# Reordering at the phase joins: the first query projection and PSUM bank layout of the stick-breaking phase, the place of the sum of squares in the gate phase, and vector-engine order in the last head pair

A Trainium2 kernel in raw Bass, reviewed for correctness before it was run.

## The reference

~~~python
import jax, jax.numpy as jnp
from jax import lax
import numpy as np
D_MODEL = 1024
BATCH = 1
SEQ = 512
DEPTH = 2
DEC_BATCH = 8
DEC_SEQ = 16
PAST_LEN = 128
CHUNK = 64
QBLOCK = 128
PLE_DIM = 256
H_RET = 8
DK_RET = D_MODEL // H_RET
DV_RET = 2 * DK_RET
RET_QK = H_RET * DK_RET
RET_V = H_RET * DV_RET
RET_IN = 2 * RET_QK + 2 * RET_V
H_SB = 16
HD_SB = D_MODEL // H_SB
D_FF = 2816
N_RET_LAYERS = (DEPTH + 1) // 2
N_SB_LAYERS = DEPTH // 2
ROPE_BASE = 10000.0
EPS = 1e-6
GN_EPS = 1e-5
kernel_name = 'retnet_stickbreaking_macaron_stream_step'
F32 = jnp.float32
def rmsnorm(x, g):
    xf = x.astype(F32)
    y = xf * lax.rsqrt(jnp.mean(xf * xf, axis=-1, keepdims=True) + EPS)
    return (y * g.astype(F32)).astype(x.dtype)
def half_swiglu(x, g, w_gu, w_down):
    h = rmsnorm(x, g) @ w_gu
    a, b = jnp.split(h, 2, axis=-1)
    return x + 0.5 * ((jax.nn.silu(a) * b) @ w_down)
def ple_add(x, p_i, g, w_gate, w_proj):
    gate = jax.nn.sigmoid((rmsnorm(x, g) @ w_gate).astype(F32))
    return x + (gate * (p_i @ w_proj).astype(F32)).astype(x.dtype)
def rotary(x, pos):
    half = x.shape[-1] // 2
    freqs = ROPE_BASE ** (-jnp.arange(half, dtype=F32) / half)
    ang = pos.astype(F32)[:, None] * freqs[None, :]
    cos = jnp.cos(ang)[None, :, None, :]
    sin = jnp.sin(ang)[None, :, None, :]
    xf = x.astype(F32)
    x1, x2 = xf[..., :half], xf[..., half:]
    return jnp.concatenate([x1 * cos - x2 * sin, x1 * sin + x2 * cos], axis=-1)
def retention_scan(q, k, v, s0):
    B, L, H, DK = q.shape
    DV = v.shape[-1]
    C = min(CHUNK, L)
    nc = L // C
    log_g = jnp.log1p(-(2.0 ** (-5.0 - jnp.arange(H, dtype=F32))))
    idx = jnp.arange(C, dtype=F32)
    rel = idx[:, None] - idx[None, :]
    decay_in = jnp.where(rel[None] >= 0, jnp.exp(jnp.maximum(rel, 0.0)[None] * log_g[:, None, None]), 0.0)
    decay_q = jnp.exp((idx + 1.0)[:, None] * log_g[None, :])
    decay_k = jnp.exp((C - 1.0 - idx)[:, None] * log_g[None, :])
    decay_c = jnp.exp(C * log_g)
    def to_chunks(t):
        return t.reshape(B, nc, C, H, t.shape[-1]).swapaxes(0, 1)
    def step(s, inp):
        qi, ki, vi = inp
        scores = jnp.einsum('bnhd,bmhd->bhnm', qi, ki) * decay_in[None]
        o = (jnp.einsum('bhnm,bmhe->bnhe', scores, vi)
             + jnp.einsum('bnhd,bhde->bnhe', qi, s) * decay_q[None, :, :, None])
        s = (decay_c[None, :, None, None] * s
             + jnp.einsum('bmhd,bmhe->bhde', ki * decay_k[None, :, :, None], vi))
        return s, o
    s_final, o = lax.scan(step, s0.astype(F32), (to_chunks(q), to_chunks(k), to_chunks(v)))
    return o.swapaxes(0, 1).reshape(B, L, H, DV), s_final
def retention_mixer(xn, pos, s0, w_in, w_out):
    B, L, _ = xn.shape
    proj = xn @ w_in
    q = proj[..., :RET_QK].reshape(B, L, H_RET, DK_RET)
    k = proj[..., RET_QK:2 * RET_QK].reshape(B, L, H_RET, DK_RET)
    v = proj[..., 2 * RET_QK:2 * RET_QK + RET_V].reshape(B, L, H_RET, DV_RET).astype(F32)
    g = proj[..., 2 * RET_QK + RET_V:].astype(F32)
    q = rotary(q, pos)
    k = rotary(k, pos) * (DK_RET ** -0.5)
    o, s_new = retention_scan(q, k, v, s0)
    mu = jnp.mean(o, axis=-1, keepdims=True)
    var = jnp.mean(jnp.square(o - mu), axis=-1, keepdims=True)
    o = (o - mu) * lax.rsqrt(var + GN_EPS)
    y = (jax.nn.silu(g) * o.reshape(B, L, RET_V)).astype(xn.dtype) @ w_out
    return y, s_new
def sb_project(xn, w_qkv):
    B, L, _ = xn.shape
    qkv = (xn @ w_qkv).reshape(B, L, 3, H_SB, HD_SB)
    return qkv[:, :, 0], qkv[:, :, 1], qkv[:, :, 2]
def sb_block(q, k, v, q_pos, k_pos):
    z = jnp.einsum('bqhd,bkhd->bhqk', q.astype(F32), k.astype(F32)) * (HD_SB ** -0.5)
    valid = (k_pos[None, :] < q_pos[:, None])[None, None]
    log_1m = jnp.where(valid, jax.nn.log_sigmoid(-z), 0.0)
    log_a = jax.nn.log_sigmoid(z) + lax.cumsum(log_1m, axis=3, reverse=True) - log_1m
    a = jnp.where(valid, jnp.exp(log_a), 0.0)
    return jnp.einsum('bhqk,bkhd->bqhd', a, v.astype(F32)).astype(q.dtype)
def sb_prompt(q, k, v):
    B, S, H, D = q.shape
    nb = S // QBLOCK
    pos = jnp.arange(S)
    qb = q.reshape(B, nb, QBLOCK, H, D).swapaxes(0, 1)
    pb = pos.reshape(nb, QBLOCK)
    ob = lax.map(lambda args: sb_block(args[0], k, v, args[1], pos), (qb, pb))
    return ob.swapaxes(0, 1).reshape(B, S, H, D)
def setup_inputs(seed: int = 0) -> dict:
    key = jax.random.key(seed)
    ks = jax.random.split(key, 24)
    def nrm(k, shape, scale):
        return jax.random.normal(k, shape, F32) * scale
    def gain(k, shape):
        return 1.0 + 0.02 * jax.random.normal(k, shape, F32)
    return {
        'x_prompt': nrm(ks[0], (BATCH, SEQ, D_MODEL), 1.0),
        'x_sample': nrm(ks[1], (DEC_BATCH, DEC_SEQ, D_MODEL), 1.0),
        'p_prompt': nrm(ks[2], (DEPTH, BATCH, SEQ, PLE_DIM), 1.0),
        'p_sample': nrm(ks[3], (DEPTH, DEC_BATCH, DEC_SEQ, PLE_DIM), 1.0),
        'state_ret': nrm(ks[4], (N_RET_LAYERS, DEC_BATCH, H_RET, DK_RET, DV_RET), 0.5),
        'cache_sb_k': nrm(ks[5], (N_SB_LAYERS, DEC_BATCH, PAST_LEN, H_SB, HD_SB), 1.0),
        'cache_sb_v': nrm(ks[6], (N_SB_LAYERS, DEC_BATCH, PAST_LEN, H_SB, HD_SB), 1.0),
        'norm_ffn_a': gain(ks[7], (DEPTH, D_MODEL)),
        'w_ffn_a_gu': nrm(ks[8], (DEPTH, D_MODEL, 2 * D_FF), D_MODEL ** -0.5),
        'w_ffn_a_down': nrm(ks[9], (DEPTH, D_FF, D_MODEL), D_FF ** -0.5),
        'norm_mix': gain(ks[10], (DEPTH, D_MODEL)),
        'ret_w_in': nrm(ks[11], (N_RET_LAYERS, D_MODEL, RET_IN), D_MODEL ** -0.5),
        'ret_w_out': nrm(ks[12], (N_RET_LAYERS, RET_V, D_MODEL), RET_V ** -0.5),
        'sb_w_qkv': nrm(ks[13], (N_SB_LAYERS, D_MODEL, 3 * H_SB * HD_SB), D_MODEL ** -0.5),
        'sb_w_out': nrm(ks[14], (N_SB_LAYERS, H_SB * HD_SB, D_MODEL), (H_SB * HD_SB) ** -0.5),
        'norm_ffn_b': gain(ks[15], (DEPTH, D_MODEL)),
        'w_ffn_b_gu': nrm(ks[16], (DEPTH, D_MODEL, 2 * D_FF), D_MODEL ** -0.5),
        'w_ffn_b_down': nrm(ks[17], (DEPTH, D_FF, D_MODEL), D_FF ** -0.5),
        'norm_ple': gain(ks[18], (DEPTH, D_MODEL)),
        'ple_w_gate': nrm(ks[19], (DEPTH, D_MODEL, D_MODEL), D_MODEL ** -0.5),
        'ple_w_proj': nrm(ks[20], (DEPTH, PLE_DIM, D_MODEL), PLE_DIM ** -0.5),
        'norm_final': gain(ks[21], (D_MODEL,)),
    }
def reference(x_prompt, x_sample, p_prompt, p_sample, state_ret, cache_sb_k, cache_sb_v,
              norm_ffn_a, w_ffn_a_gu, w_ffn_a_down, norm_mix, ret_w_in, ret_w_out,
              sb_w_qkv, sb_w_out, norm_ffn_b, w_ffn_b_gu, w_ffn_b_down,
              norm_ple, ple_w_gate, ple_w_proj, norm_final):
    Bp, Sp, _ = x_prompt.shape
    Ls = x_sample.shape[1]
    past = cache_sb_k.shape[2]
    pos_p = jnp.arange(Sp)
    pos_s = past + jnp.arange(Ls)
    k_pos_s = jnp.arange(past + Ls)
    hp, hs = x_prompt, x_sample
    ret_p, ret_s, kp_l, vp_l, ks_l, vs_l = [], [], [], [], [], []
    for i in range(DEPTH):
        j = i // 2
        hp = half_swiglu(hp, norm_ffn_a[i], w_ffn_a_gu[i], w_ffn_a_down[i])
        hs = half_swiglu(hs, norm_ffn_a[i], w_ffn_a_gu[i], w_ffn_a_down[i])
        xn_p = rmsnorm(hp, norm_mix[i])
        xn_s = rmsnorm(hs, norm_mix[i])
        if i % 2 == 0:
            s0 = jnp.zeros((Bp, H_RET, DK_RET, DV_RET), F32)
            yp, sp = retention_mixer(xn_p, pos_p, s0, ret_w_in[j], ret_w_out[j])
            ys, ss = retention_mixer(xn_s, pos_s, state_ret[j], ret_w_in[j], ret_w_out[j])
            ret_p.append(sp)
            ret_s.append(ss)
        else:
            qp, kp, vp = sb_project(xn_p, sb_w_qkv[j])
            op = sb_prompt(qp, kp, vp)
            yp = op.reshape(Bp, Sp, H_SB * HD_SB) @ sb_w_out[j]
            qs, kn, vn = sb_project(xn_s, sb_w_qkv[j])
            k_all = jnp.concatenate([cache_sb_k[j].astype(kn.dtype), kn], axis=1)
            v_all = jnp.concatenate([cache_sb_v[j].astype(vn.dtype), vn], axis=1)
            os_ = sb_block(qs, k_all, v_all, pos_s, k_pos_s)
            ys = os_.reshape(os_.shape[0], Ls, H_SB * HD_SB) @ sb_w_out[j]
            kp_l.append(kp)
            vp_l.append(vp)
            ks_l.append(kn)
            vs_l.append(vn)
        hp = hp + yp.astype(hp.dtype)
        hs = hs + ys.astype(hs.dtype)
        hp = half_swiglu(hp, norm_ffn_b[i], w_ffn_b_gu[i], w_ffn_b_down[i])
        hs = half_swiglu(hs, norm_ffn_b[i], w_ffn_b_gu[i], w_ffn_b_down[i])
        hp = ple_add(hp, p_prompt[i], norm_ple[i], ple_w_gate[i], ple_w_proj[i])
        hs = ple_add(hs, p_sample[i], norm_ple[i], ple_w_gate[i], ple_w_proj[i])
    y_prompt = rmsnorm(hp, norm_final)
    y_sample = rmsnorm(hs, norm_final)
    state_ret_prompt = jnp.stack(ret_p)
    state_ret_sample = jnp.stack(ret_s)
    sb_k_prompt = jnp.stack(kp_l)
    sb_v_prompt = jnp.stack(vp_l)
    sb_k_sample = jnp.stack(ks_l)
    sb_v_sample = jnp.stack(vs_l)
    return (y_prompt, y_sample, state_ret_prompt, state_ret_sample,
            sb_k_prompt, sb_v_prompt, sb_k_sample, sb_v_sample)
_drawn_inputs = setup_inputs
def setup_inputs(seed=0):
    import zlib
    import numpy as np
    out = dict(_drawn_inputs(seed))
    spreads = {}
    factors = {'norm_ffn_a': 4.548,
     'norm_ffn_b': 6.433,
     'norm_ple': 64.0,
     'norm_final': 7.512,
     'cache_sb_k': 8.0,
     'cache_sb_v': 4.305}
    for name, (base, spread) in spreads.items():
        noise = np.random.default_rng([zlib.crc32(name.encode()), seed]).standard_normal(out[name].shape)
        drawn = base * np.exp(spread * noise) if base else spread * noise
        out[name] = __import__('jax').numpy.asarray(drawn.astype(out[name].dtype))
    for name, factor in factors.items():
        out[name] = (out[name] * factor).astype(out[name].dtype)
    return out
~~~

## The kernel before

This version passed the check below.

Parts that the change does not touch are left out, as marked.

~~~python
import math
from concourse import mybir
from contextlib import ExitStack
P = 128
D = 1024
KT = D // P
SEQ, STREAMS, STEP = 512, 8, 16
TOK = SEQ + STREAMS * STEP
TT = TOK // P
HALF = TOK // 2
H_RET, DV = 8, 256
H_SB, HD = 16, 64
PAIRS = H_SB * HD // P
D_FF = 2816
PIECES = (4, 6, 6, 6)
assert sum(PIECES) * P == D_FF
FFN_SLOTS = sum(2 * nf + KT for nf in PIECES)
PLAIN = 4
FAST = (0,) + PIECES[1:]
assert PIECES[0] == PLAIN
LAST = len(PIECES) - 1
SEVEN_DOWN = (1, 2)
B11, T1, B21, T2, T3, B22, T4 = range(7)
JOBS = [FAST[n] + KT // 2 * (n in SEVEN_DOWN) for n in range(len(PIECES))]
PIECE_AT = [2 * sum(PIECES[:n]) + KT * n for n in range(len(PIECES))]
N_FAST = sum(JOBS)
BLK = 4 * P
RET_SLOTS, SB_SLOTS, PLE_SLOTS = 64, 32, 10
N_SLOTS = 4 * FFN_SLOTS + RET_SLOTS + SB_SLOTS + 2 * PLE_SLOTS
CREDIT = 4
EPS, GN_EPS = 1e-6, 1e-5
LN_SHIFT = -40
ZC = 1536
ZB = {(0, 0): (0, 0), (0, 1): (0, 512), (0, 3): (0, 896), (0, 2): (0, 1024), (1, 2): (0, 1280),
      (1, 0): (1, 0), (1, 1): (1, 512), (1, 3): (1, 896)}
ZW = [SEQ - P * _b for _b in range(4)]
Z_PAST, Z_NEW = 1024, 1280
RET_PRE = ["q0", "k0"]
RET_BODY = []
# ... lines 40 to 42 left out
RET_LAST = [u for u in RET_BODY if u not in ("g11", "Q0", "SS10", "SS11", "TO10", "TO11", "K0")]
RET_LAST += ["g11", "TO10", "TO11", "SS10", "SS11"] + [f"w{d}" for d in range(KT)]
RET_BODY += [f"w{d}" for d in range(KT)]
RET_SHIFT = -len(RET_BODY) % 4
RET_STEPS = H_RET // 2
def ret_bank(o, uses, use):
    return (o + uses.index(use) + RET_SHIFT * (use[0] == "w" and uses is RET_BODY)) % 4
RET_FILLS = len(RET_PRE) + (RET_STEPS - 1) * len(RET_BODY) + len(RET_LAST)
def ret_slot(use, last=False):
    own = ["q0", "k0", "V0", "U0", "g00", "g01", "q1", "k1", "V1", "U1", "g10", "g11"] + ["Q0", "K0"] * (not last)
    return len(own) + int(use[1]) // 2 if use[0] == "w" else own.index(use)
def _sb_order():
    def proj(n, r):
        return [(n, r, h) for h in range(2)]
    def out(n, first):
        return [("w", n, d, h) for d in range(first, first + 4) for h in range(2)]
    order = proj("q", 0) + proj("k", 0) + proj("v", 0) + [("T", 0), ("ZA", 0), ("ZB", 0)]
    for r in range(1, PAIRS - 1):
        a = r - 1
        order += proj("q", r) + proj("k", r) + [("v", r, 0), ("RA", a), ("RB", a), ("v", r, 1)]
        order += [("S", a), ("T", r), ("A", a), ("ZA", r), ("ZB", r)]
        order += {2: out(0, 0), 3: out(0, 4), 4: out(1, 0)}.get(r, [])
    r, a = PAIRS - 1, PAIRS - 2
    order += proj("q", r) + proj("k", r) + [("RA", a), ("RB", a)] + out(1, 4) + [("S", a), ("A", a), ("ZA", r), ("ZB", r)]
    order += out(2, 0) + proj("v", r) + [("RA", r), ("RB", r)] + out(2, 4) + [("T", r), ("S", r), ("A", r)]
    return order + [("y", d) for d in range(KT)]
SB_ORDER = _sb_order()
SB_FILL = {use: n + 1 for n, use in enumerate(SB_ORDER)}
SB_FREE, _n = {}, 0
# ... lines 72 to 74 left out
SB_FILLS, SB_UNITS = len(SB_ORDER), _n
SB_SLOT, _at = {}, []
for _use in SB_ORDER:
    if _use[0] in "qkvwy":
        _key = _use[:2] if _use[0] in "qkv" else (_use[0], _use[1] if _use[0] == "w" else 0, _use[-2 if _use[0] == "w" else 1] // 4)
        if _key not in _at:
            _at.append(_key)
        SB_SLOT[_use] = _at.index(_key)
SB_STREAM = _at
assert len(SB_STREAM) == SB_SLOTS
def sb_banks(use):
    if use[0] in "ZR" or use[0][0] in "ZR":
        return tuple(range(2, 8))
    if use[0] in "qkv":
        return (2 * "qkv".index(use[0]) + use[2] if use[1] == 0 else use[2],)
    if use[0] == "w":
        return (use[3],)
    if use[0] == "y":
        u = (1, 2, 3, 0)[use[1] % 4]
        return (2 * u, 2 * u + 1)
    return {"T": (0, 1) if use[1] == 0 else (5, 6), "S": (7,), "A": (0,)}[use[0]]
def sb_before(use):
    at = SB_ORDER.index(use)
    users = [u for u in SB_ORDER[:at] if u[0][0] not in "ZR" and set(sb_banks(u)) & set(sb_banks(use))]
    return max([SB_FREE[u] for u in users], default=-1)
PLE_USES = [("p", _d) for _d in range(KT)] + [("g", _d) for _d in range(KT)]
def ple_slot(kind, d):
    return d // 4 if kind == "p" else 2 + d
PAD = {"ret": 1, "sb": 1}
class At:
    def __init__(self, phases):
        self.of = []
        n = fill = unit = fed = g = ple = fast = 0
        for i, ph in enumerate(phases):
            self.of.append(dict(i=i, kind=ph, n=n, fill=fill, unit=unit, fed=fed, g=g, ple=ple, fast=fast, norm=i,
                                ss=3 if ph == "sb" else unit % 4,
                                last=i == len(phases) - 1,
                                split_p=ph == "ffn" and phases[i + 1:i + 2] == ["ple"],
                                ss_after=int(not i or phases[i - 1] in ("ple", "sb")),
# ... lines 114 to 122 left out
def trunk(nc, phases, xT, pT, gains, wst, ones_d, ident_d, negtri_d, cs_d, dec_d, rmask_d, smask_d, gpow_d,
          bmask_d, bcap_d, st_d, kc_d, vc_d, y_o, stp_o, sts_o, k_o, v_o):
    F, R = mybir.dt.float32, mybir.dt.float32r
    ALU, ACT = mybir.AluOpType, mybir.ActivationFunctionType
# ... lines 127 to 129 left out
    with ctx:
        def sb(name, shape, dt=F, on=ctx):
            return on.enter_context(nc.sbuf_tensor(name, shape, dt))
# ... lines 133 to 215 left out
        ps = ctx.enter_context(nc.psum_tensor("ps", [P, 8, 512], F))
        def sem(name):
            return ctx.enter_context(nc.semaphore(name))
# ... lines 219 to 385 left out
        def _(pe):
# ... lines 387 to 419 left out
            def ffn(c):
# ... lines 421 to 424 left out
                def by_quarters(m):
                    p, u = (c["n"] + m) % 2, (c["unit"] + 1 + m) % 4
                    for n, (kh, h) in enumerate(((0, 0), (1, 0), (1, 1), (0, 1))):
# ... lines 428 to 435 left out
                        last.then_inc(s_read if n < 3 else s_fill, 1)
                def product(d, n, out, start, blocks=None):
                    at = {1: 4, 2: 5, 3: 3, 4: 2, 5: 0, 6: 1, 7: 6}[n]
                    wh, wl = w_block(w_hi, wx_hi, at, d["width"]), w_block(w_lo, wx_lo, at, d["width"])
# ... lines 440 to 451 left out
                def split_up_to(operand):
                    order = ("T1", "T3", "T2", "B11", "B21", "B22", "T4")
                    pe.wait_ge(s_tlo, CREDIT + 7 * (c["g"] // sum(PIECES)) + order.index(operand) + 1)
                def third(d):
                    pe.wait_ge(s_wlo, CREDIT + c["n"] + d["m"] + 2)
                    if d["kind"] == "gu":
                        pe.wait_ge(s_snap3, CREDIT + d["e"] + 1)
                        product(d, 3, d["y"], False).then_inc(s_prod[3], 1)
                    else:
                        pe.wait_ge(s_glo, CREDIT + d["f"] + 1)
                        pe.wait_ge(s_snap2, CREDIT + d["q"] + 1)
                        product(d, 3, d["z"], False).then_inc(s_prod[3], 1)
                def fourth(d):
                    pe.wait_ge(s_c22, CREDIT + d["q"] + 1)
                    product(d, 4, d["x"], False).then_inc(s_fill, 2)
                def winograd(piece):
                    for old, d, _ in jobs_of(c, piece):
                        start_of = piece == 1 and d["kind"] == "gu" and d["first"]
                        after_start = piece == 1 and old and old["kind"] == "gu" and old["first"]
                        first_down = d["kind"] == "dn" and d["first"]
                        def second(blocks=None):
                            pe.wait_ge(s_lo12, CREDIT + d["q"] + 1)
                            if start_of:
# ... lines 475 to 477 left out
                        def fifth():
                            pe.wait_ge(s_lo56, CREDIT + d["q"] + 1)
                            product(d, 5, d["y"], True).then_inc(s_prod[5], 1)
                        def sixth(blocks=None):
                            pe.wait_ge(s_lo56, CREDIT + d["q"] + 1)
                            pe.wait_ge(s_snap1, CREDIT + d["q"] + 1)
# ... lines 484 to 493 left out
                        if start_of:
                            split_up_to("B11")
                        product(d, 1, d["x"], True).then_inc(s_prod[1], 1)
                        if first_down:
                            fifth()
# ... lines 499 to 518 left out
                        pe.wait_ge(s_snap2, CREDIT + d["q"] + 1)
                        product(d, 7, d["x"], False).then_inc(s_prod[7], 1)
                    if piece == LAST:
                        third(d)
# ... lines 523 to 558 left out
                            project(c, m + d, 0, 0, (c["unit"] + 1 + m + d) % 4, [(k, k) for k in range(nf)],
                                    tiles(g_hi), tiles(g_lo))
                    if nf_at != LAST:
                        m += KT
                        continue
                    for j in range(KT):
                        step(m + j, 0, 0)
                        project(c, m + j, 0, 0, (c["unit"] + 1 + m + j) % 4, [(k, k) for k in range(nf)],
                                tiles(g_hi), tiles(g_lo), ready if j == 0 else None)
                    m += KT
            def ple(c):
                for n, (kind, d) in enumerate(PLE_USES):
                    unit = c["unit"] + 1 + n
                    slot = ple_slot(kind, d)
                    pe.wait_ge(s_wlo, CREDIT + c["n"] + slot + 1)
                    pe.wait_ge(s_free, CREDIT + free_before(c, unit))
                    if kind == "g":
                        project(c, slot, 0, 0, unit % 4, [(k, k) for k in range(KT)], x_hi, x_lo,
                                fed(c) if d == 0 else None, s_mid if d == KT - 1 else None)
                    else:
                        pe.wait_ge(s_plo, CREDIT + c["ple"] + 1)
                        t = d % 4
                        project(c, slot, 0, 0, unit % 4, [(2 * t, 0), (2 * t + 1, 1)], p_hi, p_lo)
                        if d == 2:
                            sum_squares(c)
            def ret(c):
                o = c["unit"] + 1 + len(RET_PRE)
                for use in RET_PRE:
                    unit, slot = c["unit"] + 1 + RET_PRE.index(use), ret_slot(use)
                    pe.wait_ge(s_free, CREDIT + free_before(c, unit))
                    pe.wait_ge(s_wlo, CREDIT + c["n"] + slot + 1)
                    project(c, slot, 0, 0, unit % 4, [(k, k) for k in range(KT)], x_hi, x_lo,
                            fed(c) if use == "q0" else None)
                    if use == "q0":
                        sum_squares(c)
                pe.wait_ge(s_rstd, CREDIT + 3 * (c["norm"] + 1))
# ... lines 595 to 615 left out
                def body(i, uses):
                    for idx, use in enumerate(uses):
# ... lines 618 to 653 left out
                        elif use[:2] == "KV":
                            pe.wait_ge(s_free, CREDIT + o + uses.index(f"SC{hh}") + len(RET_BODY) * i + 1)
                            for t in range(4):
                                last = nc.tensor.matmul(f[:, t * DV:(t + 1) * DV], kn[:, t, :], vn[:, t, :],
# ... lines 658 to 684 left out
                        elif use[:2] == "TO":
                            j = int(use[3])
                            pe.wait_ge(s_free, CREDIT + o + uses.index(f"OP{hh}") + len(RET_BODY) * i + 1)
                            for t in range(TT):
                                last = nc.tensor.transpose(f[:, t * P:(t + 1) * P],
# ... lines 690 to 695 left out
            def stick(c):
# ... lines 697 to 703 left out
                def projection(use):
                    kind, n, half = use[0], use[1], use[-1]
                    slot = SB_SLOT[use]
                    p = (c["n"] + slot) % 2
                    if half == 0:
                        pe.wait_ge(s_wlo, CREDIT + c["n"] + slot + 1)
                    if kind == "w":
                        released(("A", 2 * n + 1))
                        blocks = [(2 * (use[2] % 4) + k, 2 * (n % 2) + k) for k in range(2)]
                    else:
                        blocks = [(k, k) for k in range(KT)]
                    hi, lo = (y_hi, y_lo) if kind == "w" else (x_hi, x_lo)
                    cols = slice(HALF * half, HALF * (half + 1))
                    for n, (wb, xb) in enumerate(blocks):
                        if use == ("q", 0, 0):
                            pe.wait_ge(s_xlo, CREDIT + c["fed"] + n + 1)
                        wh, wl = w_hi[:, p, wb * P:(wb + 1) * P], w_lo[:, p, wb * P:(wb + 1) * P]
                        for q, (a, b) in enumerate(((wh, hi), (wh, lo), (wl, hi))):
                            last = nc.tensor.matmul(ps[:, sb_banks(use)[0], 0:HALF], a, b[:, xb, cols],
                                                    start=n == 0 and q == 0, stop=n == len(blocks) - 1 and q == 2)
                    last.then_inc(s_fill, 1)
                    if use == ("q", 0, 1):
                        sum_squares(c)
                def by_token(r):
                    released(("v", r, 1))
                    if r == PAIRS - 1:
                        pe.wait_ge(s_att, CREDIT + 2 * r + 2)
                    bank = sb_banks(("T", r))[0]
                    f = ps[:, bank:bank + 2, :].rearrange("p b c -> p (b c)")
                    for k in range(TT):
                        last = nc.tensor.transpose(f[:, k * P:(k + 1) * P], bvt[:, k * P:(k + 1) * P], ident[:])
                    last.then_inc(s_fill, 1)
                def first_logits(r):
                    par = r % 2
                    released(("k", r, 1))
                    z, z1 = zf(0), zf(1)
                    logits(z, par, 0, 2, ZB[0, 2][1], True).then_inc(s_row, 1)
                    logits(z1, par, 1, 4, Z_NEW + P, True).then_inc(s_row, 1)
                    for b in (0, 1, 3):
# ... lines 743 to 745 left out
                    logits(z1, par, 0, 4, Z_NEW, False)
                    logits(z, par, 1, 2, ZB[1, 2][1], False).then_inc(s_fill, 1)
                def past_logits(r):
                    par = r % 2
# ... lines 750 to 798 left out
                    u = sb_banks(("y", d))[0] // 2
                    slot = SB_SLOT["y", d]
                    p = (c["n"] + slot) % 2
                    for k in tiles:
                        w = slice((2 * (d % 4) + k) * P, (2 * (d % 4) + k + 1) * P)
                        last = mm3(acc(u), w_hi[:, p, w], w_lo[:, p, w], y_hi[:, 2 + k, :], y_lo[:, 2 + k, :],
                                   k == 0, k == 1)
                    if 1 in tiles:
                        last.then_inc(s_fill, 1)
                for use in SB_ORDER:
                    kind = use[0]
                    before = sb_before(use)
                    if kind[0] != "R" and kind != "ZB":
                        pe.wait_ge(s_free, CREDIT + c["unit"] + (1 + before if before >= 0 else 0))
                    if kind in "qkvw":
                        projection(use)
                    elif kind == "y":
                        d = use[1]
                        if d % 4 == 0:
                            pe.wait_ge(s_wlo, CREDIT + c["n"] + SB_SLOT[use] + 1)
                        if d == 0:
                            released(("A", PAIRS - 2))
                            pe.wait_ge(s_att, CREDIT + 2 * PAIRS)
                            last_out(0, (0,))
                            last_out(1, (0,))
# ... lines 824 to 833 left out
            pe.wait_ge(s_free, CREDIT + at.end["unit"] - 3)
            pe.wait_ge(s_ssum, CREDIT + at.end["fed"] + KT - 1)
            for h in range(2):
                nc.tensor.matmul(acc(u)[:, h, :], ones[:], ssum[:, half(h)], start=True, stop=False)
# ... lines 838 to 842 left out
        def _(act):
            for s in (s_snap1, s_snap2, s_snap3, s_ghi2, s_hi1, s_hi12, s_hi56, s_thi, s_whi, s_xhi, s_sq, s_root, s_silu, s_sig, s_gate, s_tri, s_ghi, s_phi, s_ohi, s_swap,
                      s_stp, s_sts, s_groot, s_yhi, s_soft, s_lhi, s_att):
                act.sem_inc(s, CREDIT)
            def split_hi(c, m, i, per, fill):
                cols = next_cols(c, m)
                if cols is None:
# ... lines 850 to 852 left out
                act.wait_ge(s_fill, CREDIT + fill)
                nc.scalar.activation(w_hi[:, (c["n"] + m) % 2, 0:cols], raw[:, r, 0:cols], ACT.Copy).then_inc(s_whi, 1)
            def feed_hi(norm, d):
                nc.scalar.activation(x_hi[:, d, :], x[:, d, :], ACT.Copy,
                                     scale=gain[:, norm, d:d + 1]).then_inc(s_xhi, 1)
            def square(c_fed, norm, d, s, value):
                act.wait_ge(s, CREDIT + value)
                act.wait_ge(s_ssum, CREDIT + c_fed + d - 1)
                nc.scalar.activation(sq[:, d % 2, :], x[:, d, :], ACT.Square).then_inc(s_sq, 1)
            def feed(c_fed, norm, d, s, value):
                act.wait_ge(s, CREDIT + value)
                feed_hi(norm, d)
                square(c_fed, norm, d, s, value)
            def log_tables():
                nc.scalar.preload_act_table_set("natural_log_exp_and_others")
            def root(c):
                act.wait_ge(s_free, CREDIT + c["unit"] + 1)
                nc.scalar.activation(scr[:, 1, :], scr[:, 0, :], ACT.Ln, scale=2.0 ** LN_SHIFT).then_inc(s_root, 1)
                act.wait_ge(s_root, CREDIT + 2 * c["norm"] + 1)
                nc.scalar.activation(scr[:, 2, :], scr[:, 1, :], ACT.Exp, bias=unshift[:],
                                     scale=-0.5).then_inc(s_root, 1)
            def ffn(c):
                if c["mixed"] == "ret":
                    act.wait_ge(s_stp_kept, CREDIT + H_RET)
                    act.wait_ge(s_sts_out, 32 * H_RET)
                if c["mixed"] == "sb":
                    act.wait_ge(s_k_kept, CREDIT + PAIRS)
                    act.wait_ge(s_v_kept, CREDIT + PAIRS)
                m = 0
# ... lines 882 to 1011 left out
                for nf_at, nf in enumerate(PIECES):
# ... lines 1013 to 1050 left out
                    for d in range(KT):
# ... lines 1052 to 1058 left out
                        split_hi(c, m + d, 0, 0, c["fill"] + m + d + 1)
                        if nf_at == LAST:
                            feed(c["fed"] + KT, c["norm"] + 1, d, s_free, o + m + d + 1)
                            if c["split_p"] and d == 4:
                                act.wait_ge(s_p, 16 * (c["ple"] + 1))
                                nc.scalar.activation(p_hi[:], p_raw[:], ACT.Copy).then_inc(s_phi, 1)
                    m += KT
            def ple(c):
                to = (at.end["fed"], 8) if c["last"] else (c["fed"] + KT, c["norm"] + 1)
                def updated(d):
                    return KT * c["ple"] + d + 1
                log_tables()
                root(c)
                for d in (3, KT - 1):
                    split_hi(c, ple_slot("p", d), 0, 0, c["fill"] + d + 1)
                for d in range(KT):
                    n = KT + d
                    early = d == KT - 1 and not c["last"]
                    if early:
                        act.wait_ge(s_mid, CREDIT + c["ple"] + 1)
                        act.wait_ge(s_xup, CREDIT + updated(KT // 2 - 1))
                        for k in range(KT // 2):
                            feed_hi(to[1], k)
                        act.wait_ge(s_fill, CREDIT + c["fill"] + n + 1)
                        act.wait_ge(s_xup, CREDIT + updated(KT - 2))
                        for k in range(KT // 2, KT - 2):
                            feed_hi(to[1], k)
# ... lines 1086 to 1397 left out
        def _(dve):
# ... lines 1399 to 1435 left out
            def ffn(c):
# ... lines 1437 to 1649 left out
                for nf_at, nf in enumerate(PIECES):
                    gbase = c["g"] + sum(PIECES[:nf_at])
                    if nf_at == 0:
# ... lines 1653 to 1657 left out
                        for j in range(2 * PLAIN):
# ... lines 1659 to 1663 left out
                            if j % 2 == 0:
                                dve.wait_ge(s_glo, CREDIT + f - 1)
                                tt(halves(t), acc(u), halves(rstd[:]), ALU.mult).then_inc(s_free, 1)
                                if j >= 2:
                                    split_lo(c, j, 0, 0)
                                dve.wait_ge(s_silu, CREDIT + f + 1)
                                tt(scr[:, 2 + k, :], scr[:, 2 + k, :], rstd[:], ALU.mult).then_inc(s_sr, 1)
                            else:
                                if j == 2 * PLAIN - 1:
                                    split_lo(c, j, 0, 0)
                                dve.wait_ge(s_sr, CREDIT + f + 1)
                                tt(halves(t), acc(u), halves(scr[:, 2 + k, :]), ALU.mult).then_inc(s_free, 1)
                                if 2 <= j < 2 * PLAIN - 1:
                                    split_lo(c, j, 0, 0)
# ... lines 1678 to 1698 left out
                    for d in range(KT):
                        u = (o + m + d) % 4
                        dve.wait_ge(s_fill, CREDIT + c["fill"] + m + d + 1)
                        xd = halves(x[:, d, :])
                        stt(out=xd, in0=acc(u), scalar=0.5, in1=xd, op0=ALU.mult, op1=ALU.add).then_inc(s_free, 1)
                        if nf_at == LAST or d < KT - 2:
                            split_lo(c, m + d, 0, 0)
                        if nf_at == 0 and d < 5:
                            t_low((6, 1, 2, 3, 4)[d], 3 + d)
                        if nf_at == LAST:
                            feed_lo(c["fed"] + KT, c["norm"] + 1, d)
                            if c["split_p"] and d == 4:
                                dve.wait_ge(s_phi, CREDIT + c["ple"] + 1)
                                tt(p_lo[:], p_raw[:], p_hi[:].bitcast(F), ALU.subtract).then_inc(s_plo, 1)
                        elif d == KT - 4:
                            first = fast_pairs(c, nf_at + 1)[0]
                            s1_s2(first)
                            s3(first)
                        elif d == KT - 3:
                            lo12(first)
                            s4(first)
                            lo7(first)
                        elif d == KT - 2:
                            lo56(first)
                    m += KT
            def ple(c):
                def filled(n):
                    dve.wait_ge(s_fill, CREDIT + c["fill"] + n + 1)
                    return acc((c["unit"] + 1 + n) % 4)
                to = (c["fed"] + KT, c["norm"] + 1)
                mean_square(c)
                for d in range(KT):
                    nc.vector.tensor_copy(halves(proj[:, d, :]), filled(d)).then_inc(s_free, 1)
                    if d == 2:
                        one_over_root(c)
                    if d % 4 == 3:
                        split_lo(c, ple_slot("p", d), 0, 0)
                for d in range(KT):
                    n, count = KT + d, KT * c["ple"] + d
                    if d == KT - 1 and c["last"]:
                        dve.wait_ge(s_sig, CREDIT + count - 1)
                        gate = filled(n)
                        for h in range(2):
                            tt(scr[:, 1, half(h)], gate[:, h, :], rstd[:, half(h)], ALU.mult).then_inc(s_end_v, 1)
                        for h in range(2):
                            dve.wait_ge(s_end_a, 1 + h)
                            tt(scr[:, 3, half(h)], scr[:, 3, half(h)], proj[:, d, half(h)], ALU.mult).then_inc(s_end_v, 1)
                        for h in range(2):
                            dve.wait_ge(s_end_v, 3 + h)
                            tt(x[:, d, half(h)], x[:, d, half(h)], scr[:, 3, half(h)], ALU.add).then_inc(s_end_v, 1)
                        continue
                    early = d == KT - 1 and not c["last"]
# ... lines 1751 to 1761 left out
                    t = scr[:, 2 + d % 2, :]
                    tt(t, t, proj[:, d, :], ALU.mult).then_inc(s_gated, 1)
                    dve.wait_ge(s_gated, CREDIT + count + 1)
                    tt(x[:, d, :], x[:, d, :], t, ALU.add).then_inc(s_xup, 1)
                    if early:
                        for k in range(KT - 2, KT):
                            feed_lo(*to, k)
                        split_lo(c, ple_slot("g", d), 0, 0)
            def ret(c):
                o = c["unit"] + 1 + len(RET_PRE)
                n_u = len(RET_BODY)
                def rot(n, h, part, fill, free, between=None):
                    out = (qf, kf)[n]
                    dve.wait_ge(s_fill, CREDIT + fill)
                    dve.wait_ge(s_rd, CREDIT + 2 * h + n + 1)
                    tt(halves(scr[:, 0, :]), acc(part), halves(rd[:, n, :]), ALU.mult).then_inc(s_free, 1)
                    if between is not None:
                        between()
# ... lines 1780 to 1783 left out
                    dve.wait_ge(s_rt, CREDIT + 4 * h + 2 * n + 2)
                    tt(out[:], out[:], scr[:, 1, :], ALU.add).then_inc(s_rot, 1)
                def body(i, uses):
                    last = uses is RET_LAST
# ... lines 1788 to 1809 left out
                    def states(hh):
                        for half in range(2):
                            use = f"SS{hh}{half}"
                            dve.wait_ge(s_fill, CREDIT + fill(use))
                            s4 = s0[:, 4 * half:4 * half + 4, :].rearrange("p s c -> p (s c)")
                            tt(s4, s4, flat(u(use)), ALU.add).then_inc(s_free, 1)
                    for hh in range(2):
                        h = 2 * i + hh
# ... lines 1818 to 1834 left out
                        def gate(j):
                            use = f"g{hh}{j}"
                            dve.wait_ge(s_fill, CREDIT + fill(use))
                            tt(halves(sg[:, j, :]), acc(u(use)), halves(rstd[:]), ALU.mult).then_inc(s_free, 1)
                            if not (late and j):
                                split(use)
# ... lines 1841 to 1845 left out
                        for t in range(1, 4):
                            dve.wait_ge(s_kvs, CREDIT + 3 * h + t)
                            tt(sp_[:, t, :], kv[:, t * DV:(t + 1) * DV], sp_[:, t - 1, :],
                               ALU.add).then_inc(s_kvs if t < 3 else s_free, 1)
                        if not late:
                            gate(1)
# ... lines 1852 to 1864 left out
                        dve.wait_ge(s_aggr, CREDIT + h + 1)
                        ts(gn[:, 0, :], mv[:, :, 1], GN_EPS, None, ALU.add).then_inc(s_gn, 1)
                        dve.wait_ge(s_groot, CREDIT + h + 1)
                        nc.vector.reciprocal(gn[:, 2, :], gn[:, 1, :]).then_inc(s_gn, 1)
# ... lines 1869 to 1892 left out
                    for d in range(KT):
                        use = f"w{d}"
                        dve.wait_ge(s_fill, CREDIT + fill(use))
                        xd = halves(x[:, d, :])
                        tt(xd, xd, acc(u(use)), ALU.add).then_inc(s_free, 1 + PAD["ret"] * (last and d == KT - 1))
                        if d % 2:
                            split(use)
# ... lines 1900 to 1912 left out
            def stick(c):
# ... lines 1914 to 1925 left out
                def softplus(piece, pair):
                    dve.wait_ge(s_soft, CREDIT + 6 * pair + 4 + piece + 1)
                    stt(out=e[:, piece, :], in0=zf(piece), scalar=0.0, in1=e[:, piece, :],
                        op0=ALU.max, op1=ALU.add).then_inc(s_sp, 1)
                    dve.wait_ge(s_sp, CREDIT + 2 * (2 * pair + piece) + 1)
                    masked(e[:, piece, :], piece, bmask, ALU.mult).then_inc(s_sp, 1)
                def llo(piece, pair):
                    dve.wait_ge(s_lhi, CREDIT + 2 * pair + piece + 1)
                    tt(l_lo[:, piece, :], e[:, piece, :], l_hi[:, piece, :].bitcast(F), ALU.subtract).then_inc(s_llo, 1)
# ... lines 1935 to 1943 left out
                def half(name, pair, par, h, filled, bank=0):
# ... lines 1945 to 1957 left out
                    elif name == "k":
                        if h == 0:
                            dve.wait_ge(s_k_kept, CREDIT + pair - 1)
                        tt(bk[:, par, cols], ps[:, bank + h, 0:HALF], rstd[:, cols], ALU.mult).then_inc(s_free, 1)
                    else:
                        if h == 0:
                            dve.wait_ge(s_v_kept, CREDIT + pair)
                        tt(bvt[:, cols], ps[:, bank + h, 0:HALF], rstd[:, cols], ALU.mult).then_inc(s_free, 1)
                def filled(use):
                    return c["fill"] + SB_FILL[use]
                def by_token(r):
                    dve.wait_ge(s_fill, CREDIT + filled(("T", r)))
                    bank = sb_banks(("T", r))[0]
                    nc.vector.tensor_copy(bv[:, r % 2, :, :].rearrange("p t c -> p (t c)"),
                                          ps[:, bank:bank + 2, :].rearrange("p b c -> p (b c)")[:, 0:TOK]
                                          ).then_inc(s_free, 1)
                def proj(name, r, h):
                    half(name, r, r % 2, h, filled((name, r, h)), sb_banks((name, r, 0))[0])
                def split(use):
                    split_lo(c, SB_SLOT[use], 0, 0)
                def capped(a, piece):
                    cap(piece, filled(("RA", a) if piece == 0 else ("RB", a)))
                def add(n, d, h):
                    cols = slice(HALF * h, HALF * (h + 1))
                    dve.wait_ge(s_fill, CREDIT + filled(("w", n, d, h)))
                    tt(x[:, d, cols], x[:, d, cols], ps[:, h, 0:HALF], ALU.add).then_inc(s_free, 1)
                def add_four(n, first):
                    for d in range(first, first + 4):
                        for h in range(2):
# ... lines 1987 to 2012 left out
                    capped(a, 1)
                    proj("v", r, 1)
                    split(("v", r, 1))
                    ylo("S", a)
                    by_token(r)
                    ylo("A", a)
                    if r in (2, 3, 4):
                        add_four(*{2: (0, 0), 3: (0, 4), 4: (1, 0)}[r])
                r, a = PAIRS - 1, PAIRS - 2
                proj("q", r, 0)
                softplus(0, a)
                proj("q", r, 1)
                split(("q", r, 1))
                proj("k", r, 0)
                softplus(1, a)
                llo(0, a)
                proj("k", r, 1)
                llo(1, a)
                split(("k", r, 1))
                capped(a, 0)
                capped(a, 1)
                add_four(1, 4)
                ylo("S", a)
                ylo("A", a)
                for d in range(4):
                    add(2, d, 0)
                    if d == 3:
                        softplus(0, r)
                    add(2, d, 1)
                split(("w", 2, 3, 1))
                softplus(1, r)
                proj("v", r, 0)
                llo(0, r)
                proj("v", r, 1)
                llo(1, r)
                split(("v", r, 1))
                capped(r, 0)
                capped(r, 1)
                add_four(2, 4)
                by_token(r)
                ylo("S", r)
                ylo("A", r)
                for d in range(KT):
                    dve.wait_ge(s_fill, CREDIT + filled(("y", d)))
                    xd = halves(x[:, d, :])
                    tt(xd, xd, acc(sb_banks(("y", d))[0] // 2), ALU.add).then_inc(
                        s_free, 1 + PAD["sb"] * (d == KT - 1))
                    if d:
                        feed_lo(c["fed"] + KT, c["norm"] + 1, d - 1)
                    if d == KT // 2 - 1:
                        split(("y", d))
                feed_lo(c["fed"] + KT, c["norm"] + 1, KT - 1)
                split(("y", KT - 1))
# ... lines 2066 to 2072 left out
            for d in range(1, KT):
                dve.wait_ge(s_sq, CREDIT + d + 1)
                if d == 1:
                    tt(ssum[:], sq[:, 0, :], sq[:, 1, :], ALU.add).then_inc(s_ssum, 2)
                else:
                    dve.wait_ge(s_ssum, CREDIT + d)
                    tt(ssum[:], ssum[:], sq[:, d % 2, :], ALU.add).then_inc(s_ssum, 1)
            for c in plan:
                {"ffn": ffn, "ret": ret, "sb": stick, "ple": ple}[c["kind"]](c)
            for h in range(2):
                dve.wait_ge(s_ss, CREDIT + at.end["norm"] + 1 + h)
                ts(scr[:, 0, half(h)], acc(at.end["ss"])[:, h, :], 1.0 / D, EPS, ALU.mult, ALU.add).then_inc(s_end_v, 1)
            for h in range(2):
                dve.wait_ge(s_end_a, 7 + h)
# ... lines 2087 to 2092 left out
            for h in range(2):
                dve.wait_ge(s_end_v, 11 + h)
                stt(out=rstd[:, half(h)], in0=scr[:, 1, half(h)], scalar=1.5, in1=scr[:, 2, half(h)],
                    op0=ALU.add, op1=ALU.mult).then_inc(s_end_v, 1)
            dve.wait_ge(s_end_v, 14)
            for d in range(KT):
# ... lines 2099 to 2102 left out
PHASES = ["ffn", "ret", "ffn", "ple", "ffn", "sb", "ffn", "ple"]
# ... lines 2104 to 2106 left out
def _stream(inputs, phases, np):
    out, ffn_at, ret_at, sb_at, ple_at = [], 0, 0, 0, 0
    def put(blocks):
        for b in blocks:
            b = b.reshape(P, -1)
# ... lines 2112 to 2166 left out
def _constants(np):
    f32 = np.float32
    pos = np.concatenate([np.arange(SEQ), np.tile(128 + np.arange(STEP), STREAMS)]).astype(f32)
    idx = np.concatenate([np.arange(SEQ), np.tile(np.arange(STEP), STREAMS)]).astype(np.float64)
# ... lines 2171 to 2205 left out
_ORDER = ["xT", "pT", "gains", "wst", "ones_d", "ident_d", "negtri_d", "cs_d", "dec_d", "rmask_d", "smask_d", "gpow_d",
          "bmask_d", "bcap_d", "st_d", "kc_d", "vc_d"]
_OUTS = [("y_o", (KT, P, TOK)), ("stp_o", (H_RET, P, DV)), ("sts_o", (H_RET, P, STREAMS, DV)),
         ("k_o", (PAIRS, P, TOK)), ("v_o", (PAIRS, P, TOK))]
def _program(nc, arrays, phases, mybir):
    args = [nc.dram_tensor(n, arrays[n].shape, mybir.dt.float32, kind="ExternalInput").ap() for n in _ORDER]
    args += [nc.dram_tensor(n, shape, mybir.dt.float32, kind="ExternalOutput").ap() for n, shape in _OUTS]
# ... lines 2213 to 2234 left out
~~~

## The change

The change shortens the stalls where one phase hands over to the next. In the stick-breaking phase, the first query projection runs seven of its eight blocks for both halves before it needs the last normalised row, and its first half may begin while the feed-forward phase is still finishing. The first logits need only q and k, so v moves to banks 0 and 1 and `ZA` goes ahead of the first transpose. The gate phase does four projections before its sum of squares, and the last head pair delays weight splits so that the vector engine serves the attention chain first.

~~~diff
--- before.py
+++ after.py
@@ -55,9 +55,9 @@
     def proj(n, r):
         return [(n, r, h) for h in range(2)]
     def out(n, first):
         return [("w", n, d, h) for d in range(first, first + 4) for h in range(2)]
-    order = proj("q", 0) + proj("k", 0) + proj("v", 0) + [("T", 0), ("ZA", 0), ("ZB", 0)]
+    order = proj("q", 0) + proj("k", 0) + proj("v", 0) + [("ZA", 0), ("T", 0), ("ZB", 0)]
     for r in range(1, PAIRS - 1):
         a = r - 1
         order += proj("q", r) + proj("k", r) + [("v", r, 0), ("RA", a), ("RB", a), ("v", r, 1)]
         order += [("S", a), ("T", r), ("A", a), ("ZA", r), ("ZB", r)]
@@ -85,9 +85,9 @@
 def sb_banks(use):
     if use[0] in "ZR" or use[0][0] in "ZR":
         return tuple(range(2, 8))
     if use[0] in "qkv":
-        return (2 * "qkv".index(use[0]) + use[2] if use[1] == 0 else use[2],)
+        return (2 * "vqk".index(use[0]) + use[2] if use[1] == 0 else use[2],)
     if use[0] == "w":
         return (use[3],)
     if use[0] == "y":
         u = (1, 2, 3, 0)[use[1] % 4]
@@ -97,8 +97,11 @@
     at = SB_ORDER.index(use)
     users = [u for u in SB_ORDER[:at] if u[0][0] not in "ZR" and set(sb_banks(u)) & set(sb_banks(use))]
     return max([SB_FREE[u] for u in users], default=-1)
 PLE_USES = [("p", _d) for _d in range(KT)] + [("g", _d) for _d in range(KT)]
+SUM_AT = 4
+def ple_unit(c, n):
+    return c["unit"] + n + (n >= SUM_AT)
 def ple_slot(kind, d):
     return d // 4 if kind == "p" else 2 + d
 PAD = {"ret": 1, "sb": 1}
 class At:
@@ -567,9 +570,9 @@
                                 tiles(g_hi), tiles(g_lo), ready if j == 0 else None)
                     m += KT
             def ple(c):
                 for n, (kind, d) in enumerate(PLE_USES):
-                    unit = c["unit"] + 1 + n
+                    unit = ple_unit(c, n)
                     slot = ple_slot(kind, d)
                     pe.wait_ge(s_wlo, CREDIT + c["n"] + slot + 1)
                     pe.wait_ge(s_free, CREDIT + free_before(c, unit))
                     if kind == "g":
@@ -578,9 +581,10 @@
                     else:
                         pe.wait_ge(s_plo, CREDIT + c["ple"] + 1)
                         t = d % 4
                         project(c, slot, 0, 0, unit % 4, [(2 * t, 0), (2 * t + 1, 1)], p_hi, p_lo)
-                        if d == 2:
+                        if d == SUM_AT - 1:
+                            pe.wait_ge(s_free, CREDIT + c["unit"] + SUM_AT - 3)
                             sum_squares(c)
             def ret(c):
                 o = c["unit"] + 1 + len(RET_PRE)
                 for use in RET_PRE:
@@ -712,19 +716,30 @@
                         blocks = [(2 * (use[2] % 4) + k, 2 * (n % 2) + k) for k in range(2)]
                     else:
                         blocks = [(k, k) for k in range(KT)]
                     hi, lo = (y_hi, y_lo) if kind == "w" else (x_hi, x_lo)
-                    cols = slice(HALF * half, HALF * (half + 1))
-                    for n, (wb, xb) in enumerate(blocks):
-                        if use == ("q", 0, 0):
-                            pe.wait_ge(s_xlo, CREDIT + c["fed"] + n + 1)
+                    def product(n, of, half):
+                        wb, xb = blocks[n]
+                        cols = slice(HALF * half, HALF * (half + 1))
                         wh, wl = w_hi[:, p, wb * P:(wb + 1) * P], w_lo[:, p, wb * P:(wb + 1) * P]
                         for q, (a, b) in enumerate(((wh, hi), (wh, lo), (wl, hi))):
-                            last = nc.tensor.matmul(ps[:, sb_banks(use)[0], 0:HALF], a, b[:, xb, cols],
+                            last = nc.tensor.matmul(ps[:, sb_banks(of)[0], 0:HALF], a, b[:, xb, cols],
                                                     start=n == 0 and q == 0, stop=n == len(blocks) - 1 and q == 2)
+                        return last
+                    if (kind, n) == ("q", 0):
+                        for n in range(KT - 1):
+                            if half == 0:
+                                pe.wait_ge(s_xlo, CREDIT + c["fed"] + n + 1)
+                            product(n, use, half)
+                        if half == 1:
+                            pe.wait_ge(s_xlo, CREDIT + c["fed"] + KT)
+                            for h in range(2):
+                                product(KT - 1, ("q", 0, h), h).then_inc(s_fill, 1)
+                            sum_squares(c)
+                        return
+                    for n in range(len(blocks)):
+                        last = product(n, use, half)
                     last.then_inc(s_fill, 1)
-                    if use == ("q", 0, 1):
-                        sum_squares(c)
                 def by_token(r):
                     released(("v", r, 1))
                     if r == PAIRS - 1:
                         pe.wait_ge(s_att, CREDIT + 2 * r + 2)
@@ -807,9 +822,11 @@
                         last.then_inc(s_fill, 1)
                 for use in SB_ORDER:
                     kind = use[0]
                     before = sb_before(use)
-                    if kind[0] != "R" and kind != "ZB":
+                    if use == ("q", 0, 0):
+                        pe.wait_ge(s_free, CREDIT + c["unit"] - 1)
+                    elif kind[0] != "R" and kind != "ZB":
                         pe.wait_ge(s_free, CREDIT + c["unit"] + (1 + before if before >= 0 else 0))
                     if kind in "qkvw":
                         projection(use)
                     elif kind == "y":
@@ -865,9 +882,9 @@
                 square(c_fed, norm, d, s, value)
             def log_tables():
                 nc.scalar.preload_act_table_set("natural_log_exp_and_others")
             def root(c):
-                act.wait_ge(s_free, CREDIT + c["unit"] + 1)
+                act.wait_ge(s_free, CREDIT + c["unit"] + 1 + (SUM_AT if c["kind"] == "ple" else 0))
                 nc.scalar.activation(scr[:, 1, :], scr[:, 0, :], ACT.Ln, scale=2.0 ** LN_SHIFT).then_inc(s_root, 1)
                 act.wait_ge(s_root, CREDIT + 2 * c["norm"] + 1)
                 nc.scalar.activation(scr[:, 2, :], scr[:, 1, :], ACT.Exp, bias=unshift[:],
                                      scale=-0.5).then_inc(s_root, 1)
@@ -1067,11 +1084,11 @@
                 to = (at.end["fed"], 8) if c["last"] else (c["fed"] + KT, c["norm"] + 1)
                 def updated(d):
                     return KT * c["ple"] + d + 1
                 log_tables()
+                split_hi(c, ple_slot("p", 3), 0, 0, c["fill"] + 4)
                 root(c)
-                for d in (3, KT - 1):
-                    split_hi(c, ple_slot("p", d), 0, 0, c["fill"] + d + 1)
+                split_hi(c, ple_slot("p", KT - 1), 0, 0, c["fill"] + KT)
                 for d in range(KT):
                     n = KT + d
                     early = d == KT - 1 and not c["last"]
                     if early:
@@ -1723,17 +1740,18 @@
                     m += KT
             def ple(c):
                 def filled(n):
                     dve.wait_ge(s_fill, CREDIT + c["fill"] + n + 1)
-                    return acc((c["unit"] + 1 + n) % 4)
+                    return acc(ple_unit(c, n) % 4)
                 to = (c["fed"] + KT, c["norm"] + 1)
-                mean_square(c)
                 for d in range(KT):
                     nc.vector.tensor_copy(halves(proj[:, d, :]), filled(d)).then_inc(s_free, 1)
-                    if d == 2:
+                    if d == SUM_AT + 1:
                         one_over_root(c)
                     if d % 4 == 3:
                         split_lo(c, ple_slot("p", d), 0, 0)
+                    if d == SUM_AT - 1:
+                        mean_square(c)
                 for d in range(KT):
                     n, count = KT + d, KT * c["ple"] + d
                     if d == KT - 1 and c["last"]:
                         dve.wait_ge(s_sig, CREDIT + count - 1)
@@ -2021,14 +2039,14 @@
                 r, a = PAIRS - 1, PAIRS - 2
                 proj("q", r, 0)
                 softplus(0, a)
                 proj("q", r, 1)
-                split(("q", r, 1))
-                proj("k", r, 0)
                 softplus(1, a)
                 llo(0, a)
+                proj("k", r, 0)
+                llo(1, a)
                 proj("k", r, 1)
-                llo(1, a)
+                split(("q", r, 1))
                 split(("k", r, 1))
                 capped(a, 0)
                 capped(a, 1)
                 add_four(1, 4)
@@ -2038,19 +2056,22 @@
                     add(2, d, 0)
                     if d == 3:
                         softplus(0, r)
                     add(2, d, 1)
-                split(("w", 2, 3, 1))
                 softplus(1, r)
                 proj("v", r, 0)
                 llo(0, r)
+                llo(1, r)
                 proj("v", r, 1)
-                llo(1, r)
+                split(("w", 2, 3, 1))
                 split(("v", r, 1))
                 capped(r, 0)
                 capped(r, 1)
-                add_four(2, 4)
+                for d in range(4, KT):
+                    for h in range(2):
+                        add(2, d, h)
                 by_token(r)
+                split(("w", 2, KT - 1, 1))
                 ylo("S", r)
                 ylo("A", r)
                 for d in range(KT):
                     dve.wait_ge(s_fill, CREDIT + filled(("y", d)))
~~~

## The check

The check is the build for the chip, then a run in the instruction-level simulator with its race detector on. The run must end, and the outputs must be finite and agree with the reference within bounds. The ways it can end:

A. it passes
B. a data race: two accesses to the same memory (SBUF, PSUM or DRAM) that nothing orders, a PSUM bank conflict among them
C. a semaphore race: a wait that different increments can meet, or an increment or clear that is not ordered with a wait and can change what the wait sees
D. deadlock or hang: instructions wait on each other for ever, whether the build finds the cycle, the simulator stops, or the run times out
E. NaN or inf turns up in an output or on the way
F. wrong values: finite, but they differ from the reference by more than the check allows
G. a read of memory that was never written or still holds another tile's data, or an access out of bounds
H. the build refuses the kernel: no space, an operand or instruction that the hardware rules do not allow, or a check of the builder such as low-precision accumulation
I. the chip stops the program with an error

## The review, before the run

**Gate phase units.** `ple_unit` gives `unit..unit+3`, then `unit+5..unit+16`. The sum keeps index `unit+4`, whose bank pair is `unit % 4`, the same as `c["ss"]`. That pair was used by projection 0. The new wait `c["unit"] + SUM_AT - 3` equals `unit+1`, which is the release of projection 0. The vector engine releases projections 0 to 3 and then runs `mean_square`, so the count is `unit+5`. This matches `root`, which waits for `unit + 1 + 4`. The total is still 17.

**Gate phase order.** The vector engine does `split_lo` at d == 3 before `mean_square`. The scalar engine now does the matching `split_hi` before `root`. There is no cycle. `one_over_root` at d == 5 comes after `root` can run.

**Split query product.** Blocks 0 to 6 run in each half. The last block follows for both halves, with `start` only at n == 0 and `stop` only at n == 7. The halves use separate banks, so neither clears the other's bits. `s_fill` rises twice, in SB order. Half 1 waits for `s_xlo` at `fed + KT`, and nothing producing that value waits for q.

**`ZA` before `T`.** `SB_FILL` is derived from the order, so T's fill becomes 8 and its reader follows. `sb_before(("ZA", 0))` now finds q and k in banks 2 to 5 and waits for k's release, which also follows `mean_square` on banks 6 and 7. T uses banks 0 and 1 after `released(("v", r, 1))`. Then q of pair 1 waits for T.

**Last head pair.** The delayed splits feed the slot two further on. For example, `split(("q", r, 1))` feeds `("w", 1, 4..7)`, which the PE reaches only after k, RA and RB. `split(("w", 2, KT - 1, 1))` feeds y4 to y7 and runs before `ylo`. No wait closes a loop in the visible lines. The scalar order here is left out.

**Relaxed first wait.** This is the place of least trust. `("q", 0, 0)` used to wait for `c["unit"]`, meaning every feed-forward bank was released. It now waits for `c["unit"] - 1`, so the last down-projection unit may still be unread. That is safe only if its bank pair is not the one holding bank 2, where `"vqk"` now puts q.

The unit counts are as follows.
- An ffn takes 1 + 76 = 77 units.
- A ple takes 17.
- In ret, `RET_LAST` drops seven uses and adds thirteen, while `RET_BODY` adds eight, so its length is L − 2. The total is 1 + 2 + 3L + (L − 2) + 1 = 4L + 2, which is 2 mod 4 for any L.
- Before sb the sum is 77 + (4L + 2) + 77 + 17 + 77, which is 2 mod 4.

The last ffn unit has index `unit - 1`, which is 1 mod 4. Its pair is 1, so it occupies banks 2 and 3.

Two other lines fit unit ≡ 2. `ss=3 if ph == "sb"` avoids pair 2. Also, 1 + 128 + 1 more units give 0 mod 4 after sb, which is the case where `PAD["sb"]` is needed with y7 in pair 0.

Could another wait order the two accesses?
- `s_wlo` for sb slot 0 comes from the split at d == 6, before the d == 7 `stt`.
- `s_xlo` for blocks 0 to 6 is also satisfied before d == 7.
- The PE therefore finishes d == 7 and can write bank 2 with `start=True` while the vector engine's `stt(out=xd, in0=acc(u), ...)` reads banks 2 and 3.
- `("q", 0, 1)` does wait for `c["unit"]`, but only after q00 has written.

The Trainium skill's PSUM page says a TensorE write and a VectorE access to one bank and quadrant at once is a collision that the hardware does not arbitrate. With the old layout q sat in pair 0, whose last user is released at exactly `unit - 1`. The relaxed wait fits that layout and not the new one.

The residual doubt is that the `At` increments and `RET_BODY` are not shown.

Chances: A 17%, B 73%, C 2%, D 3%, E 1%, F 2%, G 1%, H 0.5%, I 0.5%.

Forecast: B

## The result

The version failed with a data race.

~~~text
PsumBankConflict: PSUM bank conflict (core 0): DVE READ(ps) and the earlier PE WRITE(ps) both use PSUM bank 2, partitions 0-31, and nothing orders them: the earlier instruction is PE instruction #12789 and engine DVE is only synchronized with PE instructions through #12783. Two engines may not access one 2048-byte PSUM bank within the same 32-partition quadrant at the same time, reads included and whether or not their bytes overlap (here partitions 0-127 on PE and 0-127 on DVE): the bank is one single-ported RAM per partition and the hardware does not arbitrate. On trn2 the NEFF runs to completion and NRT reports TRAINIUM_NC_ERROR_TYPE_PSUM_COLLISION (NRT_EXEC_COMPLETED_WITH_ERR, code 1004), a colliding read can return corrupted data and a colliding Activation or DVE write is mostly dropped; measured for every pairing of a PE write, an Activation read or write and a DVE read or write in one block, clean across quadrants and across banks. Order the two with a semaphore wait, or put them on different banks. (neuron-cc's scheduler fences such pairs, in a pass concourse does not run; Tile serializes the accesses to each PSUM bank.)
Prior Instruction I-15918 :  PE Matmult out=[dt.float32@ps_set+1024:[[4096, 128], [1, 320]]] in=[dt.float32r@x_hi_set+640:[[5120, 128], [1, 320]], dt.float32r@w_lo_set+128:[[2048, 128], [1, 128]]] start_tensor_calc=False stop_tensor_calc=False tile_size=(128, 128) tile_position=(0, 0) 
Current Instruction I-31295 : DVE TensorScalarPtr wait:S[s_fill]>=400 out=[dt.float32@x_set+4480:[[5120, 128], [1, 640]]] in=[dt.float32@ps_set+1024:[[4096, 128], [512, 2], [1, 320]], 0.5, dt.float32@x_set+4480:[[5120, 128], [1, 640]]] op0=AluOpType.mult reverse0=False op1=AluOpType.add reverse1=False apply_transpose=False is_tensor_scalar_addr=False is_scalar_tensor_tensor=True is_tensor_tensor_scan=False negate_second_output=False  update:S[s_free]++1
~~~

## The repair

A later version passed the same check. Against the failing version:

~~~diff
--- before.py
+++ after.py
@@ -80,19 +80,19 @@
         if _key not in _at:
             _at.append(_key)
         SB_SLOT[_use] = _at.index(_key)
 SB_STREAM = _at
 assert len(SB_STREAM) == SB_SLOTS
 def sb_banks(use):
     if use[0] in "ZR" or use[0][0] in "ZR":
         return tuple(range(2, 8))
     if use[0] in "qkv":
-        return (2 * "vqk".index(use[0]) + use[2] if use[1] == 0 else use[2],)
+        return (2 * "vkq".index(use[0]) + use[2] if use[1] == 0 else use[2],)
     if use[0] == "w":
         return (use[3],)
     if use[0] == "y":
         u = (1, 2, 3, 0)[use[1] % 4]
         return (2 * u, 2 * u + 1)
     return {"T": (0, 1) if use[1] == 0 else (5, 6), "S": (7,), "A": (0,)}[use[0]]
 def sb_before(use):
     at = SB_ORDER.index(use)
     users = [u for u in SB_ORDER[:at] if u[0][0] not in "ZR" and set(sb_banks(u)) & set(sb_banks(use))]
~~~

## Why

The fault needs two lines of the change together. `return (2 * "vqk".index(use[0]) + use[2] if use[1] == 0 else use[2],)` puts `("q", 0, 0)` in bank 2 and `("q", 0, 1)` in bank 3. `pe.wait_ge(s_free, CREDIT + c["unit"] - 1)` lets `("q", 0, 0)` begin while one unit before the phase is still unreleased. The passing version had q in banks 0 and 1 and waited for `CREDIT + c["unit"]`.

The unreleased unit is the last down-projection of the feed-forward phase, d == 7, at index `unit - 1`. The unit count ahead of this phase is 2 mod 4, so that index is 1 mod 4 and its pair is banks 2 and 3.

The message confirms this. The vector instruction reads `ps_set+1024` with `[512, 2], [1, 320]`, and 1024 / 512 is bank 2, so it reads banks 2 and 3. It scales by 0.5 and adds into `x_set+4480`, and 4480 / 640 is 7. That is the `stt(out=xd, in0=acc(u), scalar=0.5, ...)` of d == 7.

The earlier instruction writes 320 columns at bank 2. It reads `x_hi_set+640`, which is block 1, and `w_lo_set+128`, the same block of weights. In `((wh, hi), (wh, lo), (wl, hi))` that is the third product of block n == 1 of `("q", 0, 0)`.

The order of events is as follows.
1. The PE finishes the down-projection of d == 7 and raises `s_fill`, the 400 in the message.
2. The vector engine has released d == 6, so `s_free` satisfies the relaxed wait.
3. Beyond the `s_wlo` of their slot, blocks 0 and 1 wait for `s_xlo` at `fed + 1` and `fed + 2`, which the vector engine feeds before d == 7.
4. The PE issues its first six matmuls into bank 2. The gap from #12783 to #12789 is also six, which fits.
5. The `stt` of d == 7 reads bank 2. Its only tie to the PE is its `s_fill` wait, which covers work before those six.

`("q", 0, 1)` still waits for `c["unit"]`, but comes after all seven early blocks of half 0.

The repair changes one string, `"vqk"` to `"vkq"`. Now q takes banks 4 and 5, k takes 2 and 3, and v keeps 0 and 1. Banks 4 and 5 are pair 2, whose last earlier user is d == 4 at index `unit - 4`. It is released when the count reaches `unit - 3`, so the unchanged wait at `unit - 1` covers it.

k now holds the pair read by d == 7. For `("k", 0, 0)`, `sb_before` finds no earlier user of bank 2 and returns -1, so the PE waits for all of `c["unit"]`. This is a cure: the early write goes to a pair whose readers the wait covers, and the early start is kept.

The repair leaves `ple_unit` and `SUM_AT`, `ZA` ahead of `T`, the split query product and the vector reordering as they were, and the repaired version passes. None of them causes this failure.

Two other forms are not run: restoring the wait to `c["unit"]`, or keeping q in banks 0 and 1 with the relaxed wait. By the same arithmetic both would order the access; in the second, pair 0's last user is d == 6, released at exactly `unit - 1`. The evidence does not show how far past block 1 the PE would have gone, nor which values would have been lost.

## On a chip

It can do harm on a chip, because nothing in the code holds the PE back from bank 2 until the vector engine has read it. The Trainium skill's PSUM page says such a collision is not arbitrated, ends with status 1004 and mostly gives the reader wrong data. Even without an overlap in time, the code's `start` on block 0 would overwrite the first half of the d == 7 result if it landed before the read; how often that timing occurs on a chip is not shown.

## The review in hindsight

The review named the fault, both instructions, the bank and the letter. The deciding step was turning the relaxed wait into a bank. It summed the units of all phases before the stick-breaking phase to 2 mod 4, placed the last feed-forward unit in pair 1, and compared that with the banks that `"vqk"` gives q. The tool's `ps_set+1024` and `x_set+4480` match that count exactly.

It also looked for another wait that might order the two accesses, and closed `s_wlo`, `s_xlo` and the later wait of `("q", 0, 1)` one by one. Its remark that the old layout fits the relaxed wait points at the same remedy as the repair, a different bank for q.

The count of ret units leaned on `RET_BODY` lines that are left out, and the review said so. No step of its argument for the race needs correcting.

## What to carry to other kernels

When a wait on a release count is relaxed by one, work out which buffer that one unit occupies and check that the early writer does not use it. Do this with the bank assignment as it stands after the change, because a wait that fits one layout can fail with another. At a phase join the last units of the old phase and the first banks of the new one can come from different formulas, as here, so reduce both to bank numbers. A later wait on the same engine does not protect a write issued before it.
